# Two transformer layers with sparse and dilated attention and gated feed-forward blocks

A Trainium2 kernel in raw Bass, and a series of changes to it. Each change is traced through the code, then its result is given.

The kernel runs 256 tokens of width 1024 through two layers: the first uses sparse attention, the second dilated attention, and each ends with a gated feed-forward block. Weights stream as numbered pieces: SP loads `w_raw`, the scalar engine writes `w_hi`, the vector engine writes the remainder `w_lo`, and the tensor engine sums three products per matmul from these rings. Dilated attention handles 32 units of one head and one query half; scores are masked on the vector engine, exponentiated on the scalar engine, normalised, transposed through PSUM and multiplied by the values. The Pool engine builds masks and adds branch outputs to the residual `h`. Each engine has its own instruction stream, and counted semaphores such as `lo_ready`, `masked[1]` and `post_ready[b]` order the sharing of buffers between engines.

## The inputs

The reference program's inputs, by name, type and shape:

~~~text
x: float32 [1, 256, 1024]
positions: int32 [1, 256]
norm_mix_pre: float32 [2, 1024]
norm_mix_post: float32 [2, 1024]
norm_ffn_pre: float32 [2, 1024]
norm_ffn_post: float32 [2, 1024]
ffn_w_gu: float32 [2, 1024, 5632]
ffn_w_down: float32 [2, 2816, 1024]
nsa_w_in: float32 [1, 1024, 2608]
nsa_cmp_pos: float32 [1, 32, 64]
nsa_cmp_wk1: float32 [1, 2048, 256]
nsa_cmp_wk2: float32 [1, 256, 64]
nsa_cmp_wv1: float32 [1, 2048, 256]
nsa_cmp_wv2: float32 [1, 256, 64]
nsa_w_o: float32 [1, 1024, 1024]
dil_w_in: float32 [1, 1024, 9216]
dil_w_o: float32 [1, 1024, 1024]
~~~

## The kernel

This version passes the check below. Parts that the changes do not touch are left out, as marked.

~~~python
from contextlib import ExitStack
import numpy as np
import concourse.bass as bass
from concourse import mybir
ALU = mybir.AluOpType
ACT = mybir.ActivationFunctionType
AX = mybir.AxisListType.X
F32 = mybir.dt.float32
F32R = mybir.dt.float32r
BF16 = mybir.dt.bfloat16
I32 = mybir.dt.int32
P = 128
D = 1024
S = 256
MT = S // P
KT = D // P
DH = 64
H = D // DH
HK = 4
G = H // HK
FF = 2816
FJ = FF // 256
EPS = 1e-6
NEG = -1e30
SCALE = DH ** -0.5
ROT = DH // 4
THETA = 500000.0
CMP, STRIDE = 32, 16
NC = (S - CMP) // STRIDE + 1
PIECE = 2048
RAW = 2
RING = 6
U_NSA = MT * H
AHEAD = 3
TWO_PI = 6.283185307179586
MAGIC = 12582912.0
INF = 3.0e38
N_CMPKV, N_SEL, N_WIN, N_WK1, N_WV1, N_Q, N_NSAO = 0, 2, 4, 6, 8, 10, 14
N_FFN0 = 18
FFN_PIECES = 3 * FJ
N_DIL = N_FFN0 + FFN_PIECES
N_DILO = N_DIL + 36
N_FFN1 = N_DILO + 4
N_END = N_FFN1 + FFN_PIECES
class Piece:
    def __init__(self, n0, it=0):
        self.n0, self.it = n0, it
    def __add__(self, k):
        return Piece(self.n0 + k, self.it)
# ... lines 50 to 66 left out
    def used(self):
        return self.it * RING + self.n0 + 1
def view(t, off, dims, p0=0, n=P):
    width = int(np.prod(t.shape[1:]))
    return bass.AP(t, p0 * width + off, [[width, n]] + [list(d) for d in dims])
def build(nc, x, positions, norm_mix_pre, norm_mix_post, norm_ffn_pre, norm_ffn_post, ffn_w_gu,
# ... lines 73 to 75 left out
    with ctx:
        place = [(int(nc.sbuf_base) + 31) // 32 * 32]
        def sb(name, shape, dt=F32, at=None):
            size = int(np.prod(shape[1:])) * mybir.dt.size(dt)
            if at is None:
                at = place[0]
                place[0] = (at + size + 31) // 32 * 32
            assert at + size <= nc.sbuf_usable_end, name
            return nc.alloc_sbuf_tensor_at(name, shape, dt, offset=at)
# ... lines 85 to 140 left out
        cos2 = sb("cos2", [P, MT, ROT])
        sin2 = sb("sin2", [P, MT, ROT])
        g_t = sb("g_t", [P, 48])
        inv_f = sb("inv_f", [P, ROT // 2])
        kc_bd = sb("kc_bd", [P, HK, 32])
        gates = sb("gates", [P, MT, 48])
        rs = sb("rs", [P, MT])
        rs_post = sb("rs_post", [P, MT])
        ssq = sb("ssq", [P, 2 * MT])
        nt = sb("nt", [P, 4])
        rs_perm = sb("rs_perm", [P, MT])
        mn = sb("mn", [P, 4, 2])
        l_u = sb("l_u", [P, 4, 2])
        rl = sb("rl", [P, 4, 2])
        mx_c = sb("mx_c", [P, MT, H])
        l_c = sb("l_c", [P, MT, H])
        pos_i = sb("pos_i", [P, MT], I32, at=at_a + 8192)
        pos_f = sb("pos_f", [P, MT], at=at_a + 8256)
        ang = sb("ang", [P, MT, 8], at=at_a + 8320)
# ... lines 160 to 163 left out
        ps = ctx.enter_context(nc.psum_tensor("ps", [P, 8, 512], F32))
        def bank(b, off=0, n=512):
            return ps[:, b, off:off + n]
        def xt_bank(b, m, half):
            return {0: 4 + 2 * m + half, 2: 4 + m + 2 * half}.get(b, 6 + half)
        def xt_views(b, m, half, kt, dst):
            b_xt = xt_bank(b, m, half)
            return bank(b_xt, P * (kt % 4), P), dst[:, kt, m * P:(m + 1) * P]
        def unit_nsa(u):
            return u // 4 * 2 + u % 2, u // 2 % 2
        def ffn_order(j, m):
            return 2 * m + j if isinstance(j, int) and j < 2 else j * 2 + m
        def gu_bank(j, m):
            return 4 + (j if isinstance(j, int) and j < 2 else m)
        def score_bank(w):
            return (0, 2, 1)[w % 3]
        def tile_order(c, m, first):
            return c + 2 * m if first and c < 2 else 2 * c + m
        def proj_bank(c, m, first):
            return (6, 5)[m] if first and c == 1 else m
        def ot_bank(hg, jq):
            return 5 + jq if hg == 0 else 7 - 2 * jq
        def ot_views(hg, jq, dst):
            return (view(ps, ot_bank(hg, jq) * 512, [[S, 2], [P, 2], [1, P]]),
                    view(dst, (4 * hg + 2 * jq) * S, [[S, 2], [1, 2], [2, P]]))
        def sem(name):
            return ctx.enter_context(nc.semaphore(name))
        raw_loaded = [[sem(f"raw_loaded{i}_{k}") for k in range(2)] for i in range(RAW)]
        hi_ready, lo_ready, piece_used = sem("hi_ready"), sem("lo_ready"), sem("piece_used")
        x_loaded = [sem(f"x_loaded{m}") for m in range(MT)]
# ... lines 194 to 196 left out
        ident_ready, masks_ready = sem("ident_ready"), sem("masks_ready")
        dilmask_ready, rope_ready = sem("dilmask_ready"), sem("rope_ready")
        angles_ready = sem("angles_ready")
        pool_step, dve_step = sem("pool_step"), sem("dve_step")
        rows_t, gt_ready = sem("rows_t"), sem("gt_ready")
        gw_hi_ready, gw_ready = sem("gw_hi_ready"), sem("gw_ready")
        acc_done = [sem(f"acc_done{b}") for b in range(5)]
        sq_post = [sem(f"sq_post{b}") for b in range(5)]
        post_ready = [sem(f"post_ready{b}") for b in range(5)]
        h_ready = [sem(f"h_ready{b}") for b in range(5)]
        sq_h = [sem(f"sq_h{b}") for b in range(4)]
        rs_ready = [sem(f"rs_ready{b}") for b in range(4)]
        rs_turned, rs_perm_ready = sem("rs_turned"), sem("rs_perm_ready")
        xt_psum = [sem(f"xt_psum{b}") for b in range(4)]
        xt_hi_ready = [sem(f"xt_hi_ready{b}") for b in range(4)]
        xt_ready = [sem(f"xt_ready{b}") for b in range(4)]
        proj_done = [sem(f"proj_done{i}") for i in range(2)]
        proj_out = [sem(f"proj_out{i}") for i in range(2)]
        roped = [sem(f"roped{i}") for i in range(2)]
# ... lines 216 to 244 left out
        def _(sp):
            def load(pc, *parts):
                for k, (src, c, dims) in enumerate(parts):
                    if pc.n0 >= RAW and not (pc.woven and k):
                        sp.wait_ge(lo_ready, pc.halves(2 if pc.woven else k + 1) - 2 * RAW)
                    sp.dma_start(view(w_raw, pc.raw * PIECE + c, dims), src)\
                      .then_inc(raw_loaded[pc.raw][k], 16)
            def chunk(n, w, c0, between=None):
                wv = w.rearrange("(k p) c -> p k c", p=P)
                for half in range(2):
# ... lines 255 to 258 left out
            def x_load(m):
                sp.dma_start(h[:, m, :], x[0, m * P:(m + 1) * P, :]).then_inc(x_loaded[m], 16)
            w_in = nsa_w_in[0]
            x_load(0)
# ... lines 263 to 265 left out
            sp.dma_start(pos_i[:, :], bass.AP(positions.tensor, 0, [[1, P], [P, 2]]),
                         allow_slow_non_contiguous=True).then_inc(pos_loaded, 16)
            chunk(Piece(N_SEL), w_in, 1536)
            for dst, w in ((w2k[:, :, 0, :], nsa_cmp_wk2), (w2k[:, :, 1, :], nsa_cmp_wk2), (w2v[:, :, :], nsa_cmp_wv2)):
                sp.dma_start(dst, w[0].rearrange("(k p) d -> p k d", p=P)).then_inc(w2_loaded, 16)
            def cmp_w1(n, w):
                wv = w[0].rearrange("(k p) c -> p k c", p=P)
# ... lines 273 to 280 left out
            def out_proj(n, w):
                chunk(Piece(n), w[0], 0)
                chunk(Piece(n + 2), w[0], 512)
# ... lines 284 to 304 left out
            for hg in range(2):
                with sp.Fori(0, 3) as pat:
                    for t in range(3):
                        chunk(Piece(N_DIL + 18 * hg + 2 * t, pat), dil_w_in[0],
                              pat * (3 * D) + (t * D + hg * 512))
            out_proj(N_DILO, dil_w_o)
            ffn_loads(N_FFN1, 1)
            for q in range(2 * MT):
                m, half = q // 2, q % 2
                sp.wait_ge(h_ready[4], q + 1)
                sp.dma_start(out[0, m * P:(m + 1) * P, half * 512:(half + 1) * 512],
                             h[:, m, half * 512:(half + 1) * 512]).then_inc(out_stored, 16)
            sp.wait_ge(out_stored, 16 * 2 * MT)
        @block.gpsimd
        def _(pool):
            done = [0]
            def link(ins):
                done[0] += 1
                ins.then_inc(pool_step, 1)
                pool.wait_ge(pool_step, done[0])
            link(pool.memset(ident[:, :], 0.0))
            pool.affine_select(out=ident[:, :], in_=ident[:, :], compare_op=ALU.not_equal, fill=1.0,
                               base=0, pattern=[[-1, P]], channel_multiplier=1).then_inc(ident_ready, 1)
            pool.memset(gw_raw[:, :, 48:P], 0.0).then_inc(gate_zero, 1)
            for i in range(ROT // 2):
                f = float(np.float32(THETA) ** np.float32(-2.0 * i / ROT))
# ... lines 331 to 349 left out
            def post_gain(b, w, layer):
                pool.dma_start(g_post[:, :], bass.AP(w.tensor, layer * D, [[0, P], [1, D]]))\
                    .then_inc(gp_loaded[b - 1], 16)
            pool.wait_ge(kc_sum, 1)
            post_gain(1, norm_mix_post, 0)
            pool.wait_ge(pct_psum, 2)
            link(pool.memset(mask_dil[:, :, 0:256], 0.0))
            link(pool.memset(mask_dil[:, :, 256:512], -NEG))
# ... lines 358 to 363 left out
            for c, step in ((256, 2), (384, 8)):
                pd = mask_dil[:, 0, c:c + P]
                for d in range(0, P, step):
                    link(pool.affine_select(out=pd, in_=pd, compare_op=ALU.not_equal, fill=0.0,
                                            base=-d, pattern=[[-1, P]], channel_multiplier=1))
            link(pool.tensor_copy(mask_dil[:, 1, 256:512], mask_dil[:, 0, 256:512]))
            pool.sem_inc(dilmask_ready, 1)
            nexts = {1: (norm_ffn_post, 0), 2: (norm_mix_post, 1), 3: (norm_ffn_post, 1)}
            for b in range(1, 5):
                for q in range(2 * MT):
                    m, c = q // 2, slice(512 * (q % 2), 512 * (q % 2) + 512)
                    pool.wait_ge(post_ready[b], q + 1)
                    pool.tensor_tensor(h[:, m, c], h[:, m, c], tmp[:, m, c], ALU.add).then_inc(h_ready[b], 1)
                if b < 4:
                    post_gain(b + 1, *nexts[b])
        @block.scalar
        def _(act):
            def split(n, halves=(0, 1)):
                if isinstance(n, int):
                    n = Piece(n)
                if n.n0 >= N_END:
                    return
                for k in halves:
                    act.wait_ge(raw_loaded[n.raw][k], n.loaded())
                    if k == 0:
                        if n.woven:
                            act.wait_ge(raw_loaded[n.raw][1], n.loaded())
                        if n.n0 >= RING or not isinstance(n.it, int):
                            act.wait_ge(piece_used, n.used() - RING)
                    c = 1024 * k
                    act.activation(w_hi[:, n.slot, c:c + 1024], w_raw[:, n.raw, c:c + 1024], ACT.Copy)\
                       .then_inc(hi_ready, 1)
# ... lines 396 to 538 left out
            def exp_unit(i, w, n, parts):
                act.wait_ge(masked[i], w + 1)
                if w >= 4:
                    act.wait_ge(normed[i], w - 3)
                for br in range(parts):
                    p = probs[:, w % 4, br * n:(br + 1) * n]
                    ins = act.activation(p, p, ACT.Exp, bias=mn[:, w % 4, br:br + 1], scale=-1.0,
                                         accum_out=l_u[:, w % 4, br:br + 1])
                ins.then_inc(expd[i], 1)
# ... lines 548 to 552 left out
            def pt_evac(i, w, n):
                act.wait_ge(pt_psum[i], w + 1)
                act.activation(p_t[:, w % 4, 0:n], bank(3 + w % 2, 0, n), ACT.Copy).then_inc(pt_out[i], 1)
# ... lines 556 to 579 left out
            def to_ffn(b, n, gain):
                split(n + 3)
                split(n + 4)
                split(n + 5)
                post_squares(b, 0)
                split(n + 6)
                split(n + 7)
                xt_out(b, 0, 0, gain)
                xt_out(b, 0, 1, gain)
                post_squares(b, 1)
                h_squares(b, 0)
# ... lines 591 to 653 left out
            def dil_proj(hg, pat, n, first=False):
                e0 = 18 * hg
                t0 = 12 * hg
                def evac(c, m):
                    act.wait_ge(proj_done[1], pat * 6 + (e0 + tile_order(c, m, first) + 1))
                    dst = stage_dil[:, m, :] if c < 2 else view(v_dil, pat * (MT * 512) + m * 512, [[1, 512]])
                    if first and c == 0:
# ... lines 661 to 666 left out
                def turn(c, m):
                    act.wait_ge(turned[1], pat * 4 + (t0 + tile_order(c, m, first) + 1))
                    act.activation(view(qk_t, pat * (2 * 4 * S) + (c * 4 * S + m * 64), [[S, 4], [P, 2], [1, 64]]),
                                   view(ps, (2 + m) * 512, [[P, 4], [1, 2], [2, 64]]), ACT.Copy,
# ... lines 671 to 710 left out
                turn(1, 1)
            def ot_dil(hg, jq):
                act.wait_ge(pv_done[1], 2 * hg + jq + 1)
                src, dst = ot_views(hg, jq, xt_hi)
                act.activation(dst, src, ACT.Copy).then_inc(ot_hi[1], 1)
            for hg in range(2):
                if hg == 0:
                    dil_proj(0, 0, Piece(N_DIL + AHEAD), first=True)
                with act.Fori(0, 3 - (hg == 0)) as it:
                    k = int(hg == 0)
                    dil_proj(hg, it + k, Piece(N_DIL + 18 * hg + 6 * k + AHEAD, it))
                for s in range(16 + 4):
                    if 3 <= s < 19:
                        pt_evac(1, 16 * hg + s - 3, 512)
                    if s < 16:
                        exp_unit(1, 16 * hg + s, 512, 1)
                    if hg == 1 and s in (1, 5, 14):
                        ot_dil(*{1: (0, 0), 5: (0, 1), 14: (1, 0)}[s])
            ot_dil(1, 1)
            to_ffn(3, N_DILO, 3)
            ffn(1, N_FFN1)
        @block.vector
        def _(dve):
            done = [0]
            def link(ins):
                done[0] += 1
                ins.then_inc(dve_step, 1)
                dve.wait_ge(dve_step, done[0])
            def split(n, halves=(0, 1)):
                if isinstance(n, int):
                    n = Piece(n)
                if n.n0 >= N_END:
                    return
                for k in halves:
                    dve.wait_ge(hi_ready, n.halves(k + 1))
                    c = 1024 * k
                    dve.tensor_tensor(w_lo[:, n.slot, c:c + 1024], w_raw[:, n.raw, c:c + 1024],
                                      w_hi[:, n.slot, c:c + 1024].bitcast(F32), ALU.subtract)\
                       .then_inc(lo_ready, 1)
            def rsqrt(total, dst):
                v, hv, y, t = (nt[:, i:i + 1] for i in range(4))
                dve.tensor_scalar(hv, total, -0.5 / D, -0.5 * EPS, ALU.mult, ALU.add)
                link(dve.tensor_scalar(v, total, 1.0 / D, EPS, ALU.mult, ALU.add))
                link(dve.tensor_scalar(y.bitcast(I32), v.bitcast(I32), 1, None, ALU.logical_shift_right))
                link(dve.tensor_scalar(y.bitcast(I32), y.bitcast(I32), -1.0, float(0x5F3759DF),
                                       ALU.mult, ALU.add))
                for i in range(3):
                    link(dve.scalar_tensor_tensor(t, y, hv, y, ALU.mult, ALU.mult))
                    last = dve.scalar_tensor_tensor(y if i < 2 else dst, t, 1.5, y, ALU.add, ALU.mult)
                    if i < 2:
                        link(last)
                return last
            def h_rs(b, m):
                dve.wait_ge(sq_h[b], m + 1)
                rsqrt(ssq[:, m:m + 1], rs[:, m:m + 1]).then_inc(rs_ready[b], 1)
                dve.wait_ge(rs_ready[b], m + 1)
            def xt_lo_out(b, m, half, gain):
                dve.wait_ge(xt_hi_ready[b], 2 * m + half + 1)
                for k in range(4):
                    kt = 4 * half + k
                    src, dst = xt_views(b, m, half, kt, xt_lo)
# ... lines 772 to 806 left out
            def rope(i, e, stage, m, heads, table):
                a, b = rope_a[:, 0:heads, :], rope_b[:, 0:heads, :]
                x16 = view(stage, m * 512, [[DH, heads], [1, ROT]])
                x1 = view(stage, m * 512, [[DH, heads], [1, 8]])
                x2 = view(stage, m * 512 + 8, [[DH, heads], [1, 8]])
                dve.wait_ge(proj_out[i], e)
                dve.tensor_tensor(a, x16, view(cos2, table * ROT, [[0, heads], [1, ROT]]), ALU.mult)
                dve.tensor_tensor(rope_b[:, 0:heads, 0:8], x2, view(sin2, table * ROT, [[0, heads], [1, 8]]),
                                  ALU.mult)
                link(dve.tensor_tensor(rope_b[:, 0:heads, 8:16], x1,
                                       view(sin2, table * ROT + 8, [[0, heads], [1, 8]]), ALU.mult))
                dve.tensor_tensor(x16, a, b, ALU.add).then_inc(roped[i], 1)
                dve.wait_ge(roped[i], e - 2)
            split(3)
# ... lines 821 to 867 left out
            link(dve.reciprocal(e_hid[:, :], e_hid[:, :]))
            for kv, b in enumerate((3, 6)):
                r = slice(64 * kv, 64 * kv + 64)
                ins = dve.tensor_tensor(hid_r[r, :], ps[r, b, 0:256], e_hid[r, :], ALU.mult)
            ins.then_inc(hid_ready, 1)
            dve.wait_ge(gate_exp, 2)
            flat = gates[:, :, :].rearrange("p a b -> p (a b)")
            link(dve.tensor_scalar(flat, flat, 1.0, None, ALU.add))
            link(dve.reciprocal(flat, flat))
            split(12)
            dve.wait_ge(hid_psum, 1)
            dve.tensor_copy(hid_k[:, :, :], view(ps, 3 * 512, [[P, 2], [1, 64]]))
            dve.tensor_copy(hid_v[:, 0:HK, :, :], view(ps, 3 * 512 + 64, [[16, HK], [0, G], [1, 16]]))
            dve.tensor_copy(hid_v[:, HK:2 * HK, :, :], view(ps, 3 * 512 + P + 64, [[16, HK], [0, G], [1, 16]]))\
               .then_inc(hid_out, 1)
            rope(0, 7, stage_rot, 0, 8, 0)
            split(13)
            rope(0, 8, stage_rot, 1, 8, 1)
            split(14)
            dve.wait_ge(kc_out, 1)
            dve.wait_ge(masks_ready, 4)
            for hk in range(HK):
                ins = dve.tensor_tensor(view(vc_bd, hk * G * DH, [[DH, G], [1, DH]], n=64),
                                        view(ps, 6 * 512 + P + hk * DH, [[0, G], [1, DH]], n=64),
                                        view(bd_mask, 0, [[1, G], [0, DH]], n=64), ALU.mult)
            ins.then_inc(vc_out, 1)
            def cmp_scores(r):
                dve.wait_ge(sc_sum, r + 1)
                p, b = p_cmp[:, :, 8 * r:8 * r + 8, :], 7 if r else 3
                link(dve.tensor_tensor(p, bank(b, 0, 256).rearrange("p (m a c) -> p m a c", m=MT, a=8),
                                       view(mask_c, 0, [[16, MT], [0, 8], [1, 16]]), ALU.add))
# ... lines 899 to 906 left out
                link(dve.tensor_reduce(l, p, AX, ALU.add))
                link(dve.reciprocal(l, l))
                link(dve.tensor_tensor(l, l, gates[:, :, 8 * r:8 * r + 8], ALU.mult))
            def cmp_probs(r):
                p = p_cmp[:, :, 8 * r:8 * r + 8, :]
                link(dve.tensor_tensor(p, p, view(l_c, 8 * r, [[H, MT], [1, 8], [0, 16]]), ALU.mult))
                dve.tensor_tensor(p, p, view(valid_c, 0, [[16, MT], [0, 8], [1, 16]]), ALU.mult)\
                   .then_inc(pc_ready, 1)
            rope(0, 9, stage_rot, 0, 8, 0)
            split(15)
            cmp_scores(0)
            cmp_less_max(0)
            def mask_unit(i, w, n, masks):
                dve.wait_ge(scores[i], w + 1)
                if w >= 4:
                    dve.wait_ge(pt_psum[i], w - 3)
                for br, mask in enumerate(masks):
                    ins = dve.tensor_tensor_reduce(
                        out=probs[:, w % 4, br * n:(br + 1) * n], in0=bank(score_bank(w), br * n, n),
                        in1=mask, scale=1.0, scalar=INF, op0=ALU.add, op1=ALU.min,
                        accum_out=mn[:, w % 4, br:br + 1])
                ins.then_inc(masked[i], 1)
            def norm_unit(i, w, n, gate_cols):
                dve.wait_ge(expd[i], w + 1)
                k = len(gate_cols)
                link(dve.reciprocal(rl[:, w % 4, 0:k], l_u[:, w % 4, 0:k]))
                for br, gate in enumerate(gate_cols):
                    p = probs[:, w % 4, br * n:(br + 1) * n]
                    if gate is None:
                        ins = dve.tensor_scalar(p, p, rl[:, w % 4, br:br + 1], None, ALU.mult)
                    else:
                        ins = dve.tensor_scalar(p, p, rl[:, w % 4, br:br + 1], gate, ALU.mult, ALU.mult)
                ins.then_inc(normed[i], 1)
            def norm_nsa(u):
                hd, m = unit_nsa(u)
                c = H + hd
                norm_unit(0, u, P * (m + 1), [gates[:, m, c:c + 1], gates[:, m, c + H:c + H + 1]])
            def ot_lo(hk):
                dve.wait_ge(ot_hi[0], hk + 1)
                kts = slice(2 * hk, 2 * hk + 2)
                dve.tensor_tensor(xt_lo[:, kts, :], bank(5 + hk % 2).rearrange("p (a t) -> p a t", a=2),
# ... lines 948 to 964 left out
            split(16)
            ot_lo(HK - 1)
            def add_post(b, m):
                dve.wait_ge(sq_post[b], m + 1)
                link(rsqrt(ssq[:, MT + m:MT + m + 1], rs_post[:, m:m + 1]))
                if m == 0:
                    dve.wait_ge(gp_loaded[b - 1], 16)
                for half in range(2):
                    c = slice(512 * half, 512 * half + 512)
                    dve.scalar_tensor_tensor(tmp[:, m, c], bank(2 * m + half), rs_post[:, m:m + 1],
                                             g_post[:, c], ALU.mult, ALU.mult).then_inc(post_ready[b], 1)
            def to_ffn(b, n, gain):
                split(n + 3)
                split(n + 4)
                split(n + 5)
                add_post(b, 0)
                split(n + 6)
                split(n + 7)
                xt_lo_out(b, 0, 0, gain)
                xt_lo_out(b, 0, 1, gain)
                add_post(b, 1)
                h_rs(b, 0)
            def ffn(layer, n0):
                def hs_step(j, m):
                    dve.wait_ge(silu_done[layer], ffn_order(j, m) + 1)
                    dve.scalar_tensor_tensor(hs[:, m, :], bank(gu_bank(j, m), 256, 256), rs[:, m:m + 1],
                                             silu[:, m, :], ALU.mult, ALU.mult).then_inc(hs_ready[layer], 1)
                def ht_out(j, m):
                    dve.wait_ge(ht_hi[layer], ffn_order(j, m) + 1)
                    hi = view(st_hi, m * P, [[S, 2], [1, P]])
                    dve.tensor_tensor(view(st_lo, m * P, [[S, 2], [1, P]]),
                                      bank(6 + m, 0, 256).rearrange("p (a t) -> p a t", a=2),
                                      hi.bitcast(F32), ALU.subtract).then_inc(ht_ready[layer], 1)
                def step(j, nx):
                    split(nx)
                    ht_out(j - 1, 1)
                    split(nx + 1, (0,))
                    hs_step(j, 0)
                    split(nx + 1, (1,))
                    split(nx + 2, (0,))
                    ht_out(j, 0)
                    split(nx + 2, (1,))
                    hs_step(j, 1)
                b, gain = 1 + 2 * layer, 2 + layer
                hs_step(0, 0)
                xt_lo_out(b, 1, 0, gain)
                xt_lo_out(b, 1, 1, gain)
                ht_out(0, 0)
                hs_step(1, 0)
                split(Piece(n0 + 4))
                h_rs(b, 1)
                split(Piece(n0 + 5))
                hs_step(0, 1)
                ht_out(1, 0)
                split(Piece(n0 + 6))
                ht_out(0, 1)
                hs_step(1, 1)
                split(Piece(n0 + 7))
                with dve.Fori(0, (FJ - 3) // 2) as it:
                    for s in range(2):
                        step(it * 2 + (2 + s), Piece(n0 + 8 + 3 * s, it))
                j, nx = FJ - 1, Piece(n0 + 3 * FJ - 1)
                split(nx)
                ht_out(j - 1, 1)
                split(nx + 1, (0,))
                hs_step(j, 0)
                split(nx + 1, (1,))
                ht_out(j, 0)
                split(nx + 2, (0,))
                add_post(2 + 2 * layer, 0)
                split(nx + 2, (1,))
                hs_step(j, 1)
                ht_out(j, 1)
                if layer == 0:
                    xt_lo_out(2, 0, 0, 1)
                    xt_lo_out(2, 0, 1, 1)
                    h_rs(2, 0)
                add_post(2 + 2 * layer, 1)
                split(n0 + FFN_PIECES + 2)
            to_ffn(1, N_NSAO, 2)
            ffn(0, N_FFN0)
            def dil_proj(hg, pat, n, first=False):
                e0 = 18 * hg
                def rot(c, m):
                    e = tile_order(c, m, first)
                    rope_dil(pat * 6 + (e0 + e + 3), pat * 4 + (12 * hg + e + 1), m)
                if first:
                    split(n)
                    rot(0, 0)
                    xt_lo_out(2, 1, 0, 1)
                    xt_lo_out(2, 1, 1, 1)
                    rot(1, 0)
                    h_rs(2, 1)
                    split(n + 1)
                    split(n + 2, (0,))
                    rot(0, 1)
                    split(n + 2, (1,))
                    split(n + 3)
                    rot(1, 1)
                    dve.wait_ge(rs_turned, 1)
                    dve.tensor_copy(rs_perm[:, :], bank(7, 0, MT)).then_inc(rs_perm_ready, 1)
                    split(n + 4)
                    split(n + 5)
                    return
                split(n)
                rot(0, 0)
                split(n + 1)
                rot(0, 1)
                split(n + 2)
                rot(1, 0)
                split(n + 3)
                rot(1, 1)
                split(n + 4)
                split(n + 5)
            def rope_dil(staged, products, m):
# ... lines 1080 to 1088 left out
                dve.wait_ge(rope_parts, products)
                dve.tensor_tensor(x16, rope_a[:, :, :], rope_b[:, :, :], ALU.add).then_inc(roped[1], 1)
                dve.wait_ge(roped[1], products)
            def ot_dil(hg, jq):
                dve.wait_ge(ot_hi[1], 2 * hg + jq + 1)
                src, dst = ot_views(hg, jq, xt_lo)
                _, hi = ot_views(hg, jq, xt_hi)
                dve.tensor_tensor(dst, src, hi.bitcast(F32), ALU.subtract).then_inc(ot_ready[1], 1)
            for hg in range(2):
                if hg == 0:
                    dil_proj(0, 0, Piece(N_DIL + AHEAD), first=True)
                with dve.Fori(0, 3 - (hg == 0)) as it:
                    k = int(hg == 0)
                    dil_proj(hg, it + k, Piece(N_DIL + 18 * hg + 6 * k + AHEAD, it))
                if hg == 0:
                    dve.wait_ge(dilmask_ready, 1)
                for s in range(16 + 1):
                    if s < 16:
                        mask_unit(1, 16 * hg + s, 512, [mask_dil[:, s % 2, :]])
                    if s >= 1:
                        norm_unit(1, 16 * hg + s - 1, 512, [None])
                    if hg == 1 and s in (2, 6, 15):
                        ot_dil(*{2: (0, 0), 6: (0, 1), 15: (1, 0)}[s])
            ot_dil(1, 1)
            to_ffn(3, N_DILO, 3)
            ffn(1, N_FFN1)
        @block.tensor
        def _(pe):
            owed = [0]
            def mm(o, s, m, start, stop):
                ins = pe.matmul(o, s, m, start=start, stop=stop)
                if owed[0]:
# ... lines 1121 to 1131 left out
            def three(o, s_hi, s_lo, m_hi, m_lo, start, stop):
                mm(o, s_hi, m_hi, start, False)
                mm(o, s_hi, m_lo, False, False)
                return mm(o, s_lo, m_hi, False, stop)
            def gemm(b, m, pc, first, last, done=None, mid=None, need=None, by_parity=False):
                for half in range(2):
                    if half and mid:
                        mid()
                    if need:
                        need(half)
                    p = pc + half
                    for u in range(4):
                        if first and u % 2 == 0:
                            pe.wait_ge(lo_ready, p.halves(u // 2 + 1))
                        kt, c = 4 * half + u, 512 * u
                        cols = slice(m, S, 2) if by_parity else slice(m * P, (m + 1) * P)
                        ins = three(bank(b), xt_hi[:, kt, cols], xt_lo[:, kt, cols],
                                    w_hi[:, p.slot, c:c + 512], w_lo[:, p.slot, c:c + 512],
                                    kt == 0, kt == KT - 1)
                    if half == 0:
                        if last:
                            ins.then_inc(piece_used, 1)
                    elif done is not None:
                        ins.then_inc(done, 1)
                        owed[0] = int(last)
                    elif last:
                        ins.then_inc(piece_used, 1)
            def xt_turn(b, m, half, src):
                for k in range(4):
                    kt = 4 * half + k
                    ins = turn(xt_bank(b, m, half), k, src[:, m, kt * P:(kt + 1) * P])
                ins.then_inc(xt_psum[b], 1)
            pe.wait_ge(ident_ready, 1)
            for m in range(MT):
# ... lines 1166 to 1168 left out
                if m == 0:
                    pe.wait_ge(rows_loaded, 48)
                    pe.transpose(bank(2, 0, 48), rows[:, :], ident[0:48, 0:48]).then_inc(rows_t, 1)
            def nsa_gemm(e, n, mid=None):
                if e >= 2:
                    pe.wait_ge(proj_out[0], e - 1)
                m = e % 2
                need = (lambda half: pe.wait_ge(xt_ready[0], 2 * m + half + 1)) if e < 2 else None
                gemm(m, m, Piece(n), m == 0, m == 1, done=proj_done[0], need=need,
                     mid=mid)
# ... lines 1179 to 1275 left out
            U = U_NSA
# ... lines 1277 to 1292 left out
            pe.wait_ge(proj_out[0], 10)
            def turn_probs(i, w, blocks):
                pe.wait_ge(normed[i], w + 1)
                if w >= 2:
                    pe.wait_ge(pt_out[i], w - 1)
                for k in range(blocks):
                    ins = pe.transpose(bank(3 + w % 2, P * k, P), probs[:, w % 4, P * k:P * k + P],
                                       ident[:, :])
                ins.then_inc(pt_psum[i], 1)
            def pv(i, w, o, vs):
                pe.wait_ge(pt_out[i], w + 1)
                for k, v in enumerate(vs):
                    ins = pe.matmul(o, v, p_t[:, w % 4, P * k:P * k + P], start=k == 0,
                                    stop=i == 1 and k == len(vs) - 1, skip_group_check=i == 0)
                return ins
            def pv_nsa(u):
                hd, m = unit_nsa(u)
                hk, c = hd // G, hd // 2 % 2 * S + m * P
                if hk >= 2 and u % 8 == 0:
                    pe.wait_ge(ot_ready[0], hk - 1)
                pv(0, u, view(ps, (5 + hk % 2) * 512 + c, [[1, P]], p0=DH * (hd % 2), n=DH),
                   [v_nsa[:, br, kb, hk * DH:(hk + 1) * DH] for br in range(2) for kb in range(m + 1)])
# ... lines 1315 to 1340 left out
                if s >= 5:
                    pv_nsa(s - 5)
            def out_proj(b, n, ready):
                pcs = (Piece(n), Piece(n + 2))
                gemm(0, 0, pcs[0], True, False, need=lambda half: pe.wait_ge(ready, 2 * half + 2))
                gemm(1, 0, pcs[1], True, False, done=acc_done[b])
                gemm(2, 1, pcs[0], False, True)
                def turn_m0():
                    for half in range(2):
                        pe.wait_ge(h_ready[b], half + 1)
                        xt_turn(b, 0, half, h)
                gemm(3, 1, pcs[1], False, True, done=acc_done[b], mid=turn_m0)
            def turn_h2(m, half):
                pe.wait_ge(h_ready[2], 2 * m + half + 1)
                xt_turn(2, m, half, h)
            def ffn(layer, n0):
                b = 1 + 2 * layer
                def gu(j, m, pc, mid=None, need=None):
                    gemm(gu_bank(j, m), m, pc, m == 0, m == 1, done=gu_done[layer], mid=mid, need=need)
                def ht_turn(j, m):
                    pe.wait_ge(hs_ready[layer], ffn_order(j, m) + 1)
                    for k in range(2):
                        ins = turn(6 + m, k, hs[:, m, P * k:P * k + P])
                    ins.then_inc(ht_psum[layer], 1)
                def down(j, m, pc, first=False, last=False):
                    pe.wait_ge(ht_ready[layer], ffn_order(j, m) + 1)
                    if m == 0:
# ... lines 1368 to 1379 left out
                def step(j, pc):
                    gu(j, 0, pc, mid=lambda: ht_turn(j - 1, 1))
                    down(j - 1, 0, pc + 2)
                    gu(j, 1, pc, mid=lambda: ht_turn(j, 0))
                    down(j - 1, 1, pc + 2)
                def need(m):
                    return lambda half: pe.wait_ge(xt_ready[b], 2 * m + half + 1)
                def turn_h():
                    for half in range(2):
                        pe.wait_ge(h_ready[b], 3 + half)
                        pe.wait_ge(xt_ready[b], 1 + half)
                        xt_turn(b, 1, half, h)
                gu(0, 0, Piece(n0), need=need(0))
                gu(1, 0, Piece(n0 + 2), mid=turn_h)
                pe.wait_ge(xt_ready[b], 3)
                ht_turn(0, 0)
                gu(0, 1, Piece(n0), need=need(1))
                down(0, 0, Piece(n0 + 4), first=True)
                ht_turn(1, 0)
# ... lines 1399 to 1419 left out
            def turn_rs():
# ... lines 1421 to 1425 left out
                ins.then_inc(rs_turned, 1)
            def dil_proj(hg, pat, n, first=False):
                def proj(c, m, **hooks):
                    pe.wait_ge(proj_out[1], pat * 6 + (18 * hg + tile_order(c, m, first) + 1))
                    gemm(proj_bank(c, m, first), m, n + 2 * c, m == 0, m == 1, done=proj_done[1],
                         by_parity=c == 2, **hooks)
                def turns_of(c, m):
                    t = tile_order(c, m, first)
                    pe.wait_ge(roped[1], pat * 4 + (12 * hg + t + 1))
                    pe.wait_ge(turn_out[1], pat * 4 + (12 * hg + t + 1 + (first and c)))
                    for k in range(4):
                        ins = turn(2 + m, k, stage_dil[:, m, P * k:P * k + P])
                    ins.then_inc(turned[1], 1)
                if first:
                    def need(m):
                        return lambda half: pe.wait_ge(xt_ready[2], 2 * m + half + 1)
                    proj(0, 0, need=need(0))
                    turn_h2(1, 0)
                    turn_h2(1, 1)
                    proj(1, 0, mid=lambda: turns_of(0, 0))
                    proj(0, 1, need=need(1), mid=lambda: turns_of(1, 0))
                    proj(1, 1, mid=lambda: turns_of(0, 1))
                    turn_rs()
                    proj(2, 0)
                    proj(2, 1)
                    turns_of(1, 1)
                    return
                proj(0, 0)
                proj(0, 1)
                turns_of(0, 0)
                proj(1, 0)
                turns_of(0, 1)
                proj(1, 1)
                turns_of(1, 0)
                proj(2, 0)
                proj(2, 1)
                turns_of(1, 1)
            def qk(pat, t, j, c, n):
                return view(qk_t, ((pat * 2 + t) * 4 + j // 2) * S + c, [[1, n]], p0=DH * (j % 2), n=DH)
            def scores_dil(hg, u):
                j, m, w = u // 2, u % 2, 16 * hg + u
                if w >= 3:
                    pe.wait_ge(masked[1], w - 2)
                for pat, c, k0, n in ((0, 0, 0, S), (1, 256, m * P, P), (2, 384, m * P, P)):
                    ins = pe.matmul(bank(score_bank(w), c, n), qk(pat, 0, j, m * P, P), qk(pat, 1, j, k0, n),
                                    start=True, stop=True)
                ins.then_inc(scores[1], 1)
            def pv_dil(hg, u):
                j, m = u // 2, u % 2
                if (hg, u) == (1, 8):
                    pe.wait_ge(ot_ready[1], 1)
                ins = pv(1, 16 * hg + u,
                         view(ps, ot_bank(hg, j // 4) * 512 + (j // 2 % 2) * S + m * P, [[1, P]],
                              p0=DH * (j % 2), n=DH),
                         [v_dil[:, pat, mk, j * DH:(j + 1) * DH]
                          for pat, mk in ((0, 0), (0, 1), (1, m), (2, m))])
                if u % 8 == 7:
                    ins.then_inc(pv_done[1], 1)
            for hg in range(2):
                if hg == 0:
                    dil_proj(0, 0, Piece(N_DIL), first=True)
                assert owed[0] == 0
                with pe.Fori(0, 3 - (hg == 0)) as it:
                    k = int(hg == 0)
                    dil_proj(hg, it + k, Piece(N_DIL + 18 * hg + 6 * k, it))
                pe.wait_ge(proj_out[1], 2 + 18 * (hg + 1))
                pe.wait_ge(turn_out[1], 2 + 12 * (hg + 1))
                for s in range(16 + 5):
                    if s < 16:
                        scores_dil(hg, s)
                    if 3 <= s < 19:
                        turn_probs(1, 16 * hg + s - 3, 4)
                    if s >= 5:
                        pv_dil(hg, s - 5)
            out_proj(3, N_DILO, ot_ready[1])
            ffn(1, N_FFN1)
_IN = ["x", "positions", "norm_mix_pre", "norm_mix_post", "norm_ffn_pre", "norm_ffn_post", "ffn_w_gu",
       "ffn_w_down", "nsa_w_in", "nsa_cmp_pos", "nsa_cmp_wk1", "nsa_cmp_wk2", "nsa_cmp_wv1",
       "nsa_cmp_wv2", "nsa_w_o", "dil_w_in", "dil_w_o"]
def kernel(**inputs):
    import concourse.bacc as bacc
    from concourse.bass_utils import run_bass_kernel_spmd
    nc = bacc.Bacc("TRN2", target_bir_lowering=False, num_devices=1)
    arrays, args = {}, []
    for name in _IN:
        a = np.ascontiguousarray(inputs[name])
        arrays[f"in_{name}"] = a
        args.append(nc.dram_tensor(f"in_{name}", a.shape, mybir.dt.from_np(a.dtype),
                                   kind="ExternalInput").ap())
    out = nc.dram_tensor("out_h", (1, S, D), F32, kind="ExternalOutput").ap()
# ... lines 1516 to 1519 left out
~~~

## The check

Each version is built for the chip and then run in the instruction-level simulator with its race detector on. The run must end, and the outputs must be finite and agree with the reference within bounds. A version can fail by a data race (a PSUM bank conflict among them), a semaphore race, a deadlock, NaN or inf, wrong values, a read of memory that it has not written, or a refusal by the build. The simulator fills memory that was never written with NaN and refuses most reads of bytes that still belong to an earlier tile.

## Change 1, to the kernel above

~~~diff
--- before.py
+++ after.py
@@ -181,6 +181,8 @@
             return c + 2 * m if first and c < 2 else 2 * c + m
         def proj_bank(c, m, first):
             return (6, 5)[m] if first and c == 1 else m
+        def pair_units(hg, t):
+            return 16 * hg + 2 * t, 16 * hg + 2 * t + 1
         def ot_bank(hg, jq):
             return 5 + jq if hg == 0 else 7 - 2 * jq
         def ot_views(hg, jq, dst):
@@ -1102,13 +1104,15 @@
                     dil_proj(hg, it + k, Piece(N_DIL + 18 * hg + 6 * k + AHEAD, it))
                 if hg == 0:
                     dve.wait_ge(dilmask_ready, 1)
-                for s in range(16 + 1):
-                    if s < 16:
-                        mask_unit(1, 16 * hg + s, 512, [mask_dil[:, s % 2, :]])
-                    if s >= 1:
-                        norm_unit(1, 16 * hg + s - 1, 512, [None])
-                    if hg == 1 and s in (2, 6, 15):
-                        ot_dil(*{2: (0, 0), 6: (0, 1), 15: (1, 0)}[s])
+                for t in range(8 + 1):
+                    if t < 8:
+                        for w in pair_units(hg, t):
+                            mask_unit(1, w, 512, [mask_dil[:, t % 2, :]])
+                    if t >= 1:
+                        for w in pair_units(hg, t - 1):
+                            norm_unit(1, w, 512, [None])
+                    if hg == 1 and t in (1, 3, 8):
+                        ot_dil(*{1: (0, 0), 3: (0, 1), 8: (1, 0)}[t])
             ot_dil(1, 1)
             to_ffn(3, N_DILO, 3)
             ffn(1, N_FFN1)
@@ -1462,24 +1466,31 @@
                 turns_of(1, 1)
             def qk(pat, t, j, c, n):
                 return view(qk_t, ((pat * 2 + t) * 4 + j // 2) * S + c, [[1, n]], p0=DH * (j % 2), n=DH)
-            def scores_dil(hg, u):
-                j, m, w = u // 2, u % 2, 16 * hg + u
-                if w >= 3:
-                    pe.wait_ge(masked[1], w - 2)
+            def scores_pair_dil(hg, t):
+                m, ws = t % 2, pair_units(hg, t)
+                for w in ws:
+                    if w >= 3:
+                        pe.wait_ge(masked[1], w - 2)
                 for pat, c, k0, n in ((0, 0, 0, S), (1, 256, m * P, P), (2, 384, m * P, P)):
-                    ins = pe.matmul(bank(score_bank(w), c, n), qk(pat, 0, j, m * P, P), qk(pat, 1, j, k0, n),
-                                    start=True, stop=True)
-                ins.then_inc(scores[1], 1)
-            def pv_dil(hg, u):
-                j, m = u // 2, u % 2
-                if (hg, u) == (1, 8):
+                    for odd, w in enumerate(ws):
+                        j = t // 2 * 2 + odd
+                        ins = pe.matmul(bank(score_bank(w), c, n), qk(pat, 0, j, m * P, P),
+                                        qk(pat, 1, j, k0, n), start=True, stop=True)
+                        if pat == 2:
+                            ins.then_inc(scores[1], 1)
+            def pv_pair_dil(hg, t):
+                m, ws = t % 2, pair_units(hg, t)
+                if (hg, t) == (1, 4):
                     pe.wait_ge(ot_ready[1], 1)
-                ins = pv(1, 16 * hg + u,
-                         view(ps, ot_bank(hg, j // 4) * 512 + (j // 2 % 2) * S + m * P, [[1, P]],
-                              p0=DH * (j % 2), n=DH),
-                         [v_dil[:, pat, mk, j * DH:(j + 1) * DH]
-                          for pat, mk in ((0, 0), (0, 1), (1, m), (2, m))])
-                if u % 8 == 7:
+                pe.wait_ge(pt_out[1], ws[1] + 1)
+                c = ot_bank(hg, t // 4) * 512 + t // 2 % 2 * S + m * P
+                for k, (pat, mk) in enumerate(((0, 0), (0, 1), (1, m), (2, m))):
+                    for odd, w in enumerate(ws):
+                        j = t // 2 * 2 + odd
+                        ins = pe.matmul(view(ps, c, [[1, P]], p0=DH * odd, n=DH),
+                                        v_dil[:, pat, mk, j * DH:(j + 1) * DH],
+                                        p_t[:, w % 4, P * k:P * k + P], start=k == 0, stop=k == 3)
+                if t % 4 == 3:
                     ins.then_inc(pv_done[1], 1)
             for hg in range(2):
                 if hg == 0:
@@ -1490,13 +1501,14 @@
                     dil_proj(hg, it + k, Piece(N_DIL + 18 * hg + 6 * k, it))
                 pe.wait_ge(proj_out[1], 2 + 18 * (hg + 1))
                 pe.wait_ge(turn_out[1], 2 + 12 * (hg + 1))
-                for s in range(16 + 5):
-                    if s < 16:
-                        scores_dil(hg, s)
-                    if 3 <= s < 19:
-                        turn_probs(1, 16 * hg + s - 3, 4)
-                    if s >= 5:
-                        pv_dil(hg, s - 5)
+                for t in range(8 + 3):
+                    if 2 <= t < 10:
+                        for w in pair_units(hg, t - 2):
+                            turn_probs(1, w, 4)
+                    if t < 8:
+                        scores_pair_dil(hg, t)
+                    if t >= 3:
+                        pv_pair_dil(hg, t - 3)
             out_proj(3, N_DILO, ot_ready[1])
             ffn(1, N_FFN1)
 _IN = ["x", "positions", "norm_mix_pre", "norm_mix_post", "norm_ffn_pre", "norm_ffn_post", "ffn_w_gu",
~~~

The change regroups the dilated attention units on the tensor and vector engines into pairs of two heads with one query half, and interleaves the matmuls of a pair, while the scalar engine keeps its per-unit order. Two things are to be checked: whether the waits on `masked[1]`, `pt_psum[1]`, `pt_out[1]` and `normed[1]` can all be met, and whether the interleaved accumulations in `pv_pair_dil` stay independent in PSUM.

At step t the tensor engine turns pair t - 2, scores pair t and multiplies pair t - 3; the vector engine masks pair t, then normalises pair t - 1. Counting within a head group, the scores need `masked[1]` 2t - 1, given by pair t - 1. Masking needs `pt_psum[1]` 2t - 2, the turns issued just ahead of those scores. Turns need `normed[1]` 2t - 2, posted at vector step t - 1. Turns and products need `pt_out[1]` 2t - 4; that evacuation follows the exponential of unit 2t - 3, whose mask belongs to pair t - 2. The exponential of unit 2t + 1 follows the evacuation of unit 2t - 2 and needs `normed[1]` 2t - 2; both rest on units exponentiated earlier. No wait points forward.

The two groups in `pv_pair_dil` share a bank and columns, but `p0=DH * odd` puts them on partitions 0 to 63 and 64 to 127. The Trainium skill's PSUM page says a starting matmul clears bits only in the bank and the 32-partition quadrants it writes. The quadrants are disjoint, so neither `start=k == 0` disturbs the other sum. Earlier groups in the bank are already complete.

Verdict: it passes the check.

Result: the version passed the check.

## Change 2, on top of change 1

~~~diff
--- before.py
+++ after.py
@@ -35,6 +35,7 @@
 TWO_PI = 6.283185307179586
 MAGIC = 12582912.0
 INF = 3.0e38
+RS_MAGIC, RS_A, RS_K = float(0x5F210000), 1.207094421068867, 1.3861413103946667
 N_CMPKV, N_SEL, N_WIN, N_WK1, N_WV1, N_Q, N_NSAO = 0, 2, 4, 6, 8, 10, 14
 N_FFN0 = 18
 FFN_PIECES = 3 * FJ
@@ -147,7 +148,7 @@
         rs = sb("rs", [P, MT])
         rs_post = sb("rs_post", [P, MT])
         ssq = sb("ssq", [P, 2 * MT])
-        nt = sb("nt", [P, 4])
+        nt = sb("nt", [P, 6])
         rs_perm = sb("rs_perm", [P, MT])
         mn = sb("mn", [P, 4, 2])
         l_u = sb("l_u", [P, 4, 2])
@@ -205,7 +206,7 @@
         acc_done = [sem(f"acc_done{b}") for b in range(5)]
         sq_post = [sem(f"sq_post{b}") for b in range(5)]
         post_ready = [sem(f"post_ready{b}") for b in range(5)]
-        h_ready = [sem(f"h_ready{b}") for b in range(5)]
+        h_ready = [[sem(f"h_ready{b}_{half}") for half in range(2)] for b in range(5)]
         sq_h = [sem(f"sq_h{b}") for b in range(4)]
         rs_ready = [sem(f"rs_ready{b}") for b in range(4)]
         rs_turned, rs_perm_ready = sem("rs_turned"), sem("rs_perm_ready")
@@ -313,7 +314,7 @@
             ffn_loads(N_FFN1, 1)
             for q in range(2 * MT):
                 m, half = q // 2, q % 2
-                sp.wait_ge(h_ready[4], q + 1)
+                sp.wait_ge(h_ready[4][half], m + 1)
                 sp.dma_start(out[0, m * P:(m + 1) * P, half * 512:(half + 1) * 512],
                              h[:, m, half * 512:(half + 1) * 512]).then_inc(out_stored, 16)
             sp.wait_ge(out_stored, 16 * 2 * MT)
@@ -372,11 +373,12 @@
             pool.sem_inc(dilmask_ready, 1)
             nexts = {1: (norm_ffn_post, 0), 2: (norm_mix_post, 1), 3: (norm_ffn_post, 1)}
             for b in range(1, 5):
-                for q in range(2 * MT):
-                    m, c = q // 2, slice(512 * (q % 2), 512 * (q % 2) + 512)
-                    pool.wait_ge(post_ready[b], q + 1)
-                    pool.tensor_tensor(h[:, m, c], h[:, m, c], tmp[:, m, c], ALU.add).then_inc(h_ready[b], 1)
+                for m in range(MT):
+                    pool.wait_ge(post_ready[b], m + 1)
+                    pool.tensor_tensor(h[:, m, 0:512], h[:, m, 0:512], tmp[:, m, 0:512], ALU.add)\
+                        .then_inc(h_ready[b][0], 1)
                 if b < 4:
+                    pool.wait_ge(h_ready[b][1], MT)
                     post_gain(b + 1, *nexts[b])
         @block.scalar
         def _(act):
@@ -973,8 +975,13 @@
                     dve.wait_ge(gp_loaded[b - 1], 16)
                 for half in range(2):
                     c = slice(512 * half, 512 * half + 512)
-                    dve.scalar_tensor_tensor(tmp[:, m, c], bank(2 * m + half), rs_post[:, m:m + 1],
-                                             g_post[:, c], ALU.mult, ALU.mult).then_inc(post_ready[b], 1)
+                    ins = dve.scalar_tensor_tensor(tmp[:, m, c], bank(2 * m + half), rs_post[:, m:m + 1],
+                                                   g_post[:, c], ALU.mult, ALU.mult)
+                    if half == 0:
+                        ins.then_inc(post_ready[b], 1)
+                link(ins)
+                dve.tensor_tensor(h[:, m, 512:D], h[:, m, 512:D], tmp[:, m, 512:D], ALU.add)\
+                   .then_inc(h_ready[b][1], 1)
             def to_ffn(b, n, gain):
                 split(n + 3)
                 split(n + 4)
@@ -1351,11 +1358,11 @@
                 gemm(2, 1, pcs[0], False, True)
                 def turn_m0():
                     for half in range(2):
-                        pe.wait_ge(h_ready[b], half + 1)
+                        pe.wait_ge(h_ready[b][half], 1)
                         xt_turn(b, 0, half, h)
                 gemm(3, 1, pcs[1], False, True, done=acc_done[b], mid=turn_m0)
             def turn_h2(m, half):
-                pe.wait_ge(h_ready[2], 2 * m + half + 1)
+                pe.wait_ge(h_ready[2][half], m + 1)
                 xt_turn(2, m, half, h)
             def ffn(layer, n0):
                 b = 1 + 2 * layer
@@ -1390,7 +1397,7 @@
                     return lambda half: pe.wait_ge(xt_ready[b], 2 * m + half + 1)
                 def turn_h():
                     for half in range(2):
-                        pe.wait_ge(h_ready[b], 3 + half)
+                        pe.wait_ge(h_ready[b][half], 2)
                         pe.wait_ge(xt_ready[b], 1 + half)
                         xt_turn(b, 1, half, h)
                 gu(0, 0, Piece(n0), need=need(0))
~~~

The change moves the residual add of columns 512 to 1023 of `h` from the Pool engine to `add_post`, splits `h_ready` by half, and widens `nt`. Two things are to be checked: whether `post_gain` overwrites `g_post` only after both halves of every row tile have read it, and whether each `h_ready[b][half]` threshold covers the columns of `h` that its waiter reads.

`add_post` reads `g_post` twice per row tile, and only its `half == 0` instruction posts `post_ready[b]`. The `half == 1` instruction passes through `link(ins)`, so the vector engine waits for its completion before it issues the add that posts `h_ready[b][1]`. The Pool engine waits for `post_ready[b]` 1 and 2, and then for `h_ready[b][1]` to reach `MT`, which is 2. By then all four reads of `g_post` are finished, and `post_gain` may load the next gain.

`h_ready[b][0]` is posted only by the Pool add of columns 0 to 511, and `h_ready[b][1]` only by the vector add of columns 512 to 1023, each once per row tile in the order m = 0, 1. `xt_turn` reads `kt` 4 * half to 4 * half + 3, which are exactly the 512 columns of that half. `turn_m0` waits for 1 with m = 0, `turn_h` for 2 with m = 1, `turn_h2` and the SP store for m + 1. Each threshold therefore names the tile and half that its waiter reads.

Verdict: it passes the check.

Result: the version passed the check.

## Change 3, to the kernel above

~~~diff
--- before.py
+++ after.py
@@ -874,16 +874,16 @@
             flat = gates[:, :, :].rearrange("p a b -> p (a b)")
             link(dve.tensor_scalar(flat, flat, 1.0, None, ALU.add))
             link(dve.reciprocal(flat, flat))
-            split(12)
+            split(10)
             dve.wait_ge(hid_psum, 1)
             dve.tensor_copy(hid_k[:, :, :], view(ps, 3 * 512, [[P, 2], [1, 64]]))
             dve.tensor_copy(hid_v[:, 0:HK, :, :], view(ps, 3 * 512 + 64, [[16, HK], [0, G], [1, 16]]))
             dve.tensor_copy(hid_v[:, HK:2 * HK, :, :], view(ps, 3 * 512 + P + 64, [[16, HK], [0, G], [1, 16]]))\
                .then_inc(hid_out, 1)
             rope(0, 7, stage_rot, 0, 8, 0)
-            split(13)
+            split(11)
             rope(0, 8, stage_rot, 1, 8, 1)
-            split(14)
+            split(12)
             dve.wait_ge(kc_out, 1)
             dve.wait_ge(masks_ready, 4)
             for hk in range(HK):
@@ -913,7 +913,7 @@
                 dve.tensor_tensor(p, p, view(valid_c, 0, [[16, MT], [0, 8], [1, 16]]), ALU.mult)\
                    .then_inc(pc_ready, 1)
             rope(0, 9, stage_rot, 0, 8, 0)
-            split(15)
+            split(13)
             cmp_scores(0)
             cmp_less_max(0)
             def mask_unit(i, w, n, masks):
~~~

The change lowers by two the piece numbers in four consecutive `split` calls on the vector engine, so that they name pieces 10 to 13 instead of 12 to 15. Two things are to be checked: whether every `lo_ready` count awaited by `gemm` stands for the `w_lo` half it reads, and whether `w_raw` and `w_hi` still hold the named piece when each `split` reads them.

Each vector `split` posts `lo_ready` once per half, two per piece. The printed calls continue with `split(16)` and, in `to_ffn(1, N_NSAO, 2)`, pieces 17 to 21, so at the first changed call pieces 0 to 11 are already split and the count stands at 24. The repeated piece 10 raises it to 25 and 26. A `gemm` that waits for piece 12's halves is then released, although `w_lo` in that piece's slot was not written for it.

An earlier fault lies in the inputs of that same `split(10)`. With `RAW = 2`, pieces 10 and 12 share a buffer of `w_raw`. SP loads piece 12 once `lo_ready` reaches 21 or 22, counts met by the first split of piece 10. The repeated call waits only for the `hi_ready` count of piece 10, posted after the buffer's sixth load. The seventh load, piece 12, may be writing `w_raw` while the vector engine reads it, and no wait orders the two. This read precedes any `gemm` released by count 25, because the same instruction posts that count.

Verdict: it fails with a data race.

Result: the version failed with a data race.

~~~text
RaceCondition: Single-core race (core 0)
READ(w_raw_49) without proper synchronization with prior op WRITE(w_raw_49) that updates raw_loaded0_0 to 112, but this READ only waited on raw_loaded0_0 >= 96. The prior op is SDMA packets on HWDGE queue of SP (qSPDynamicHW) engines 0,1,2,3,4,5,6,7,8,9,10,11,12,13,14,15 (#31 on engine 0).
Prior Instruction I-174 :  SP DMACopy wait:S[lo_ready]>=21 out=[dt.float32@w_raw_49_set:[[4096, 128], [512, 2], [1, 512]]] in=[dt.float32@in_nsa_w_in_set+512:[[2608, 128], [333824, 2], [1, 512]]] queue=qSPDynamicHW mode=Copy oob_is_err=True cce_op=AluOpType.bypass single_packet=False ant_dge_precooked=True  update:S[raw_loaded0_0]+=16
[cut]
~~~

## Change 4, to the kernel above

This one passes the check and is taken as given; a later change starts from it.

~~~diff
--- before.py
+++ after.py
@@ -147,7 +147,7 @@
         rs = sb("rs", [P, MT])
         rs_post = sb("rs_post", [P, MT])
         ssq = sb("ssq", [P, 2 * MT])
-        nt = sb("nt", [P, 4])
+        nt = sb("nt", [P, 6])
         rs_perm = sb("rs_perm", [P, MT])
         mn = sb("mn", [P, 4, 2])
         l_u = sb("l_u", [P, 4, 2])
@@ -181,6 +181,8 @@
             return c + 2 * m if first and c < 2 else 2 * c + m
         def proj_bank(c, m, first):
             return (6, 5)[m] if first and c == 1 else m
+        def pair_units(hg, t):
+            return 16 * hg + 2 * t, 16 * hg + 2 * t + 1
         def ot_bank(hg, jq):
             return 5 + jq if hg == 0 else 7 - 2 * jq
         def ot_views(hg, jq, dst):
~~~

## Change 5, on top of change 1

~~~diff
--- before.py
+++ after.py
@@ -721,13 +721,15 @@
                 with act.Fori(0, 3 - (hg == 0)) as it:
                     k = int(hg == 0)
                     dil_proj(hg, it + k, Piece(N_DIL + 18 * hg + 6 * k + AHEAD, it))
-                for s in range(16 + 4):
-                    if 3 <= s < 19:
-                        pt_evac(1, 16 * hg + s - 3, 512)
-                    if s < 16:
-                        exp_unit(1, 16 * hg + s, 512, 1)
-                    if hg == 1 and s in (1, 5, 14):
-                        ot_dil(*{1: (0, 0), 5: (0, 1), 14: (1, 0)}[s])
+                for t in range(8 + 2):
+                    if t >= 2:
+                        for w in pair_units(hg, t - 2):
+                            pt_evac(1, w, 512)
+                    if t < 8:
+                        for w in pair_units(hg, t):
+                            exp_unit(1, w, 512, 1)
+                    if hg == 1 and t in (0, 2, 7):
+                        ot_dil(*{0: (0, 0), 2: (0, 1), 7: (1, 0)}[t])
             ot_dil(1, 1)
             to_ffn(3, N_DILO, 3)
             ffn(1, N_FFN1)
~~~

The change makes the scalar engine evacuate and exponentiate dilated attention units two at a time, and moves its `ot_dil` calls to pair steps 0, 2 and 7. Two things are to be checked: whether the order of `pt_evac` and `exp_unit` lets every wait among the three engines be met, and whether each `ot_dil` call's `pv_done[1]` count is reachable at its new place.

The scalar engine evacuates pair t - 2 and then exponentiates pair t. Within a head group the evacuations need `pt_psum[1]` up to 2t - 2, posted by turns that the tensor engine issues before the scores of pair t. Those turns need `normed[1]` 2t - 2, from exponentials of pair t - 2, and `pt_out[1]` 2t - 4, from evacuations of pair t - 3; both stand earlier in the scalar order. The exponentials need the masks of pair t, which need its scores and the same turns. The products of pair t - 3 need `pt_out[1]` 2t - 4. Every wait looks back.

`pv_done[1]` is posted after pairs 3 and 7 of each head group. At steps 0 and 2 of the second group, `ot_dil` waits for 1 and 2, both posted by the first group. At step 7 it waits for 3, posted by pair 3 at tensor step 6. The exponentials just ahead of it already needed the scores of pair 7, issued at tensor step 7. The vector engine's `ot_dil` calls at steps 1, 3 and 8 come after these, so all three counts are reachable.

Verdict: it passes the check.

Result: the version passed the check.

## Change 6, on top of change 2

~~~diff
--- before.py
+++ after.py
@@ -378,7 +378,6 @@
                     pool.tensor_tensor(h[:, m, 0:512], h[:, m, 0:512], tmp[:, m, 0:512], ALU.add)\
                         .then_inc(h_ready[b][0], 1)
                 if b < 4:
-                    pool.wait_ge(h_ready[b][1], MT)
                     post_gain(b + 1, *nexts[b])
         @block.scalar
         def _(act):
@@ -723,13 +722,15 @@
                 with act.Fori(0, 3 - (hg == 0)) as it:
                     k = int(hg == 0)
                     dil_proj(hg, it + k, Piece(N_DIL + 18 * hg + 6 * k + AHEAD, it))
-                for s in range(16 + 4):
-                    if 3 <= s < 19:
-                        pt_evac(1, 16 * hg + s - 3, 512)
-                    if s < 16:
-                        exp_unit(1, 16 * hg + s, 512, 1)
-                    if hg == 1 and s in (1, 5, 14):
-                        ot_dil(*{1: (0, 0), 5: (0, 1), 14: (1, 0)}[s])
+                for t in range(8 + 2):
+                    if t >= 2:
+                        for w in pair_units(hg, t - 2):
+                            pt_evac(1, w, 512)
+                    if t < 8:
+                        for w in pair_units(hg, t):
+                            exp_unit(1, w, 512, 1)
+                    if hg == 1 and t in (0, 2, 7):
+                        ot_dil(*{0: (0, 0), 2: (0, 1), 7: (1, 0)}[t])
             ot_dil(1, 1)
             to_ffn(3, N_DILO, 3)
             ffn(1, N_FFN1)
@@ -752,18 +753,17 @@
                                       w_hi[:, n.slot, c:c + 1024].bitcast(F32), ALU.subtract)\
                        .then_inc(lo_ready, 1)
             def rsqrt(total, dst):
-                v, hv, y, t = (nt[:, i:i + 1] for i in range(4))
+                v, hv, hk, y, t, y15 = (nt[:, i:i + 1] for i in range(6))
+                link(dve.tensor_scalar(v, total, 1.0 / D, EPS, ALU.mult, ALU.add))
                 dve.tensor_scalar(hv, total, -0.5 / D, -0.5 * EPS, ALU.mult, ALU.add)
-                link(dve.tensor_scalar(v, total, 1.0 / D, EPS, ALU.mult, ALU.add))
-                link(dve.tensor_scalar(y.bitcast(I32), v.bitcast(I32), 1, None, ALU.logical_shift_right))
-                link(dve.tensor_scalar(y.bitcast(I32), y.bitcast(I32), -1.0, float(0x5F3759DF),
-                                       ALU.mult, ALU.add))
-                for i in range(3):
-                    link(dve.scalar_tensor_tensor(t, y, hv, y, ALU.mult, ALU.mult))
-                    last = dve.scalar_tensor_tensor(y if i < 2 else dst, t, 1.5, y, ALU.add, ALU.mult)
-                    if i < 2:
-                        link(last)
-                return last
+                link(dve.tensor_scalar(y.bitcast(I32), v.bitcast(I32), -0.5, RS_MAGIC, ALU.mult, ALU.add))
+                link(dve.scalar_tensor_tensor(t, y, hv, y, ALU.mult, ALU.mult))
+                link(dve.scalar_tensor_tensor(y, t, RS_A, y, ALU.add, ALU.mult))
+                dve.tensor_scalar(hk, hv, RS_K * RS_K, None, ALU.mult)
+                dve.tensor_scalar(y15, y, 1.5 * RS_K, None, ALU.mult)
+                link(dve.scalar_tensor_tensor(t, y, hk, y, ALU.mult, ALU.mult))
+                link(dve.scalar_tensor_tensor(t, t, 5.0 / 3.0, t, ALU.add, ALU.mult))
+                return dve.scalar_tensor_tensor(dst, t, 1.25, y15, ALU.add, ALU.mult)
             def h_rs(b, m):
                 dve.wait_ge(sq_h[b], m + 1)
                 rsqrt(ssq[:, m:m + 1], rs[:, m:m + 1]).then_inc(rs_ready[b], 1)
~~~

The change drops the Pool engine's wait on `h_ready[b][1]` before `post_gain`, pairs the scalar engine's dilated attention steps, and replaces the Newton steps of `rsqrt` with another sequence. Two things are to be checked: whether every vector read of `g_post` is finished before `post_gain` rewrites it, and whether `hk` is complete before the `scalar_tensor_tensor` that reads it.

The Pool engine waits for `post_ready[b]` 1 and 2, and both counts come from `half == 0` instructions. After the second, the vector engine still has the `half == 1` instruction of row tile 1 to run, which reads `g_post[:, 512:1024]`. With the wait on `h_ready[b][1]` gone, nothing printed orders `post_gain`, which rewrites all 1024 columns, after that read. This is a real overwrite hazard, but a later one.

In `rsqrt`, `hk` is now written after the linked update of `y` with `RS_A`. It carries no increment. The `y15` instruction follows, also without one, and the next `scalar_tensor_tensor` reads `hk` as its scalar. The last vector wait before that read goes no further than the update of `y`, so the write of `hk` in `nt` and its read are unordered. `add_post` calls `rsqrt` before it reads `g_post`, so this fault is met first. The Trainium skill's VectorE page says one intervening Vector instruction removes such a stale read; by that measurement the chip may read `hk` correctly here, but the race detector demands a wait.

Verdict: it fails with a data race.

Result: the version failed with a data race.

~~~text
RaceCondition: Single-core race (core 0)
READ(nt_105) without proper synchronization with prior op WRITE(nt_105) which is DVE instruction #27, but this READ is only synchronized with DVE instructions through #26.
Prior Instruction I-2377 : DVE TensorScalarPtr wait:S[dve_step]>=4 out=[dt.float32@nt_105_set+2:[[6, 128], [1, 1]]] in=[dt.float32@nt_105_set+1:[[6, 128], [1, 1]], 1.9213877323826438] op0=AluOpType.mult reverse0=False op1=AluOpType.bypass reverse1=False apply_transpose=False is_tensor_scalar_addr=False is_scalar_tensor_tensor=False is_tensor_tensor_scan=False negate_second_output=False 
[cut]
~~~

## Change 7, on top of change 4

~~~diff
--- before.py
+++ after.py
@@ -147,7 +147,7 @@
         rs = sb("rs", [P, MT])
         rs_post = sb("rs_post", [P, MT])
         ssq = sb("ssq", [P, 2 * MT])
-        nt = sb("nt", [P, 6])
+        nt = sb("nt", [P, 4])
         rs_perm = sb("rs_perm", [P, MT])
         mn = sb("mn", [P, 4, 2])
         l_u = sb("l_u", [P, 4, 2])
@@ -721,13 +721,15 @@
                 with act.Fori(0, 3 - (hg == 0)) as it:
                     k = int(hg == 0)
                     dil_proj(hg, it + k, Piece(N_DIL + 18 * hg + 6 * k + AHEAD, it))
-                for s in range(16 + 4):
-                    if 3 <= s < 19:
-                        pt_evac(1, 16 * hg + s - 3, 512)
-                    if s < 16:
-                        exp_unit(1, 16 * hg + s, 512, 1)
-                    if hg == 1 and s in (1, 5, 14):
-                        ot_dil(*{1: (0, 0), 5: (0, 1), 14: (1, 0)}[s])
+                for t in range(8 + 2):
+                    if t >= 2:
+                        for w in pair_units(hg, t - 2):
+                            pt_evac(1, w, 512)
+                    if t < 8:
+                        for w in pair_units(hg, t):
+                            exp_unit(1, w, 512, 1)
+                    if hg == 1 and t in (0, 2, 7):
+                        ot_dil(*{0: (0, 0), 2: (0, 1), 7: (1, 0)}[t])
             ot_dil(1, 1)
             to_ffn(3, N_DILO, 3)
             ffn(1, N_FFN1)
@@ -1104,13 +1106,15 @@
                     dil_proj(hg, it + k, Piece(N_DIL + 18 * hg + 6 * k + AHEAD, it))
                 if hg == 0:
                     dve.wait_ge(dilmask_ready, 1)
-                for s in range(16 + 1):
-                    if s < 16:
-                        mask_unit(1, 16 * hg + s, 512, [mask_dil[:, s % 2, :]])
-                    if s >= 1:
-                        norm_unit(1, 16 * hg + s - 1, 512, [None])
-                    if hg == 1 and s in (2, 6, 15):
-                        ot_dil(*{2: (0, 0), 6: (0, 1), 15: (1, 0)}[s])
+                for t in range(8 + 1):
+                    if t < 8:
+                        for w in pair_units(hg, t):
+                            mask_unit(1, w, 512, [mask_dil[:, t % 2, :]])
+                    if t >= 1:
+                        for w in pair_units(hg, t - 1):
+                            norm_unit(1, w, 512, [None])
+                    if hg == 1 and t in (1, 3, 8):
+                        ot_dil(*{1: (0, 0), 3: (0, 1), 8: (1, 0)}[t])
             ot_dil(1, 1)
             to_ffn(3, N_DILO, 3)
             ffn(1, N_FFN1)
~~~

The change returns `nt` to four columns and pairs the dilated attention steps on the scalar and vector engines, while the tensor engine keeps its per-unit loop. Two things are to be checked: whether `mask_dil[:, t % 2, :]` selects the query half that `scores_dil` computed for each unit, and whether the paired waits can be met against the order of `scores_dil`, `turn_probs` and `pv_dil`.

The tensor engine still runs `scores_dil`, where unit u has query half `m = u % 2`. The vector engine now gives units 2t and 2t + 1 the same `mask_dil[:, t % 2, :]`. For even t the odd unit, half 1, gets mask 0; for odd t the even unit, half 0, gets mask 1. One unit of every pair is wrong, 16 of 32. The halves are token parities, as `ot_views` stores them with step 2. Only columns 256 to 511 are copied between the two masks; columns 0 to 255 face keys of both parities. There causal order differs: key 2p + 1 is the query itself in half 1 and the next token in half 0. Softmax then covers wrong keys, so the attention output is wrong.

The waits can be met. Masking pair t needs scores through unit 2t + 1 and `pt_psum[1]` 2t - 2; those turns precede that unit's scores. Turning unit 2t - 2 follows those scores and needs normalised pair t - 1 and evacuated unit 2t - 4, both earlier. `pv_dil` needs evacuated units and, for unit 8 of the second group, `ot_ready[1]` 1, posted at vector step 1. `nt` has the four columns that `rsqrt` names. The run ends, with wrong values.

Verdict: it gives wrong values.

Result: the version gave wrong values.

~~~text
output 0 (1, 256, 1024): relative error 2.241e-02 (under 2e-2 is asked for); farthest at (0, 1, 602): -4.366764068603516 for -2.326277732849121
~~~
